# A change to a kernel

A Trainium2 kernel in raw Bass. Each change is traced through the code before it is run; then its result is given, and at the end why.

## The inputs

From the reference program:

~~~python
D_MODEL = 1024
BATCH = 1
SEQ = 256
DEPTH = 1
DEC_BATCH = 1
DEC_SEQ = 1024
PAST_LEN = 128
D_MIX = D_MODEL
POOL_WIDTH = D_MIX // 2
POOL_WINDOWS = (2, 4, 8, 16)
POOL_GROUP = POOL_WIDTH // len(POOL_WINDOWS)
MLSTM_WIDTH = D_MIX - POOL_WIDTH
MLSTM_HEADS = 4
MLSTM_HEAD_DIM = MLSTM_WIDTH // MLSTM_HEADS
CHUNK = 128
N_GATE_COLS = 4 * MLSTM_HEADS
OFF_POOL = 0
OFF_Q = OFF_POOL + POOL_WIDTH
OFF_K = OFF_Q + MLSTM_WIDTH
OFF_V = OFF_K + MLSTM_WIDTH
OFF_O = OFF_V + MLSTM_WIDTH
OFF_G = OFF_O + MLSTM_WIDTH
P_IN = OFF_G + N_GATE_COLS
N_GROUPS = 4
EXPERTS_PER_GROUP = 8
N_EXPERTS = N_GROUPS * EXPERTS_PER_GROUP
TOP_K_INNER = 2
D_EXPERT = D_MODEL // 2
MOE_BLOCK = 128
EPS = 1e-6
kernel_name = "hymba_pool_mlstm_hmoe_encoder"
_drawn_inputs = setup_inputs
def setup_inputs(seed: int = 0) -> dict:
    key = jax.random.key(seed)
    ks = jax.random.split(key, 20)
    f32 = jnp.float32
    nrm = lambda k, shape, s: jax.random.normal(k, shape, f32) * s
    H = MLSTM_HEADS
    i_bias = nrm(ks[6], (DEPTH, 2 * H), 0.1)
    f_bias = jnp.tile(jnp.linspace(3.0, 6.0, H, dtype=f32), 2)[None, :] + nrm(ks[7], (DEPTH, 2 * H), 0.1)
    return {
        "x_prompt": nrm(ks[0], (BATCH, SEQ, D_MODEL), 1.0),
        "x_sample": nrm(ks[1], (DEC_BATCH, DEC_SEQ, D_MODEL), 1.0),
        "norm1_g": 1.0 + nrm(ks[2], (DEPTH, D_MODEL), 0.05),
        "w_in": nrm(ks[3], (DEPTH, D_MODEL, P_IN), D_MODEL ** -0.5),
        "pool_w": nrm(ks[4], (DEPTH, len(POOL_WINDOWS), POOL_GROUP, POOL_GROUP), POOL_GROUP ** -0.5),
        "pool_scale": 1.0 + nrm(ks[5], (DEPTH, POOL_WIDTH), 0.1),
        "gate_b": jnp.concatenate([i_bias, f_bias], axis=-1),
        "head_norm_g": 1.0 + nrm(ks[8], (DEPTH, MLSTM_WIDTH), 0.05),
        "w_out": nrm(ks[9], (DEPTH, D_MIX, D_MODEL), D_MIX ** -0.5),
        "norm2_g": 1.0 + nrm(ks[10], (DEPTH, D_MODEL), 0.05),
        "router_group_w": nrm(ks[11], (DEPTH, D_MODEL, N_GROUPS), D_MODEL ** -0.5),
        "router_group_b": nrm(ks[12], (DEPTH, N_GROUPS), 0.01),
        "router_expert_w": nrm(ks[13], (DEPTH, D_MODEL, N_GROUPS, EXPERTS_PER_GROUP), D_MODEL ** -0.5),
        "router_expert_b": nrm(ks[14], (DEPTH, N_GROUPS, EXPERTS_PER_GROUP), 0.01),
        "expert_w_gate": nrm(ks[15], (DEPTH, N_EXPERTS, D_MODEL, D_EXPERT), D_MODEL ** -0.5),
        "expert_w_up": nrm(ks[16], (DEPTH, N_EXPERTS, D_MODEL, D_EXPERT), D_MODEL ** -0.5),
        "expert_w_down": nrm(ks[17], (DEPTH, N_EXPERTS, D_EXPERT, D_MODEL), D_EXPERT ** -0.5),
        "final_norm_g": 1.0 + nrm(ks[18], (D_MODEL,), 0.05),
    }
def setup_inputs(seed=0):
    import zlib
    import numpy as np
    out = dict(_drawn_inputs(seed))
    spreads = {}
    factors = {'router_group_b': 3.399, 'router_expert_b': 3.554}
    for name, (base, spread) in spreads.items():
        noise = np.random.default_rng([zlib.crc32(name.encode()), seed]).standard_normal(out[name].shape)
        drawn = base * np.exp(spread * noise) if base else spread * noise
        out[name] = __import__('jax').numpy.asarray(drawn.astype(out[name].dtype))
    for name, factor in factors.items():
        out[name] = (out[name] * factor).astype(out[name].dtype)
    return out
~~~

## The kernel

This version passes the check below. Parts that the changes do not touch are left out, as marked.

~~~python
from contextlib import ExitStack
import numpy as np
import concourse.bass as bass
from concourse import mybir
F32 = mybir.dt.float32
F32R = mybir.dt.float32r
BF16 = mybir.dt.bfloat16
I32 = mybir.dt.int32
ALU = mybir.AluOpType
ACT = mybir.ActivationFunctionType
AX = mybir.AxisListType
P = 128
KB = 1024
EPS = 1e-6
MASKED = -1e30
def build(nc, x_prompt, x_sample, norm1_g, w_in, pool_w, pool_scale, gate_b, head_norm_g, w_out,
          norm2_g, router_group_w, router_group_b, router_expert_w, router_expert_b,
          expert_w_gate, expert_w_up, expert_w_down, final_norm_g, y_prompt, y_sample):
    S0, D = x_prompt.shape[1:]
    S1 = x_sample.shape[1]
    T = S0 + S1
    NT = T // P
    C0 = S0 // P
    KD = D // P
    NG = pool_w.shape[1]
    WINDOWS = (2, 4, 8, 16)
    H = head_norm_g.shape[1] // P
    PW, MW = NG * P, H * P
    GR = router_group_w.shape[2]
    EPG = router_expert_w.shape[3]
    E = GR * EPG
    F = expert_w_gate.shape[3]
    KF = F // P
    NL = GR + E
# ... lines 35 to 45 left out
    units_dram = nc.dram_tensor("mlstm_units", (NT, H // 2, P, 5, 2, P), F32).ap()
    def tokens(t, a, b):
        return (a[0, t * P:(t + 1) * P, :] if t < C0 else b[0, (t - C0) * P:(t - C0 + 1) * P, :])
    base = (nc.sbuf_base + 63) // 64 * 64
    top = [base]
    def at(name, off, shape, dt):
        return nc.alloc_sbuf_tensor_at(name, shape, dt, offset=off)
    def const(name, shape, dt=F32):
        size = int(np.prod(shape[1:])) * (2 if dt == BF16 else 4)
        off = top[0]
        top[0] += (size + 31) // 32 * 32
        return at(name, off, shape, dt)
    ident = const("ident", [P, P])
    laterb = const("laterb", [P, P], BF16)
# ... lines 60 to 67 stand in the diff
    pscale = const("pscale", [P, NG])
    hgain = const("hgain", [P, H])
    gbias = const("gbias", [64, 2])
# ... lines 71 to 78 stand in the diff
    onec = const("onec", [P, 1])
    cols = const("cols", [P, NT, 3, 8])
    decay = const("decay", [P, 8, NT])
    stat = const("stat", [P, 4, NT])
    hstat = const("hstat", [P, 2, NT, H])
    slot_i = const("slot_i", [P, NT, 2], I32)
    entry = const("entry", [P, NT, 2], I32)
    swapped = const("swapped", [P, NT])
    turn_sizes = const("turn_sizes", [P, 2])
    ROWS = top[0]
# ... lines 89 to 91 left out
    rt = at("rt", ROWS + 8 * KB, [P, 512], F32)
# ... lines 93 to 96 left out
    rgs = const("rgs", [P, NT, GR])
    rd21 = const("rd21", [P, NT])
    wts = const("wts", [P, 4, NT])
    chosen = const("chosen", [P, NT, E], BF16)
    half_steps = const("half_steps", [1, 4], I32)
# ... lines 102 to 108 left out
    w_st = at("w_st", W0 + 32 * KB, [P, 2, KD, P], F32)
# ... lines 110 to 123 left out
    g_i, g_f, g_e, g_b, g_m = (at(n, A0 + 5 * KB * i, [64, T], F32)
# ... lines 125 to 127 left out
    END = V0 + 8 * KB
# ... lines 129 to 137 left out
    WGT_F, QI_F, WGT_B, QI_B, KEY_B = range(5)
    stages = [[(at(f"stage{i}", off, [P, 5, 2, P], F32), 0, 5)] for i, off in enumerate((V0, ROWS, ROWS2, W_ST))]
    stages.append([(at("stage4a", V0 + 5 * KB, [P, 3, 2, P], F32), 0, 3), (at("stage4b", W_ST + 5 * KB, [P, 2, 2, P], F32), 3, 5)])
    def stage_part(st, j):
        tile, first, _ = next(x for x in stages[st] if x[1] <= j < x[2])
# ... lines 143 to 159 left out
    xn2 = cbuf("xn2", [P, 2, D])
    x1T = cbuf("x1T", [P, KD, P])
    one_hot_rows = cbuf("one_hot_rows", [P, NT, P], BF16)
    x1 = at("x1", END - 4 * NT * D, [P, NT, D], F32)
    g2_b = at("g2_b", X0 + 72 * KB, [P, D], F32)
    og = at("og", X0 + 20 * KB, [P, 2, H, P], F32)
    sq_c = at("sq_c", X0 + 36 * KB, [P, D], F32)
# ... lines 167 to 173 left out
    gx = mbuf("gx", [P, 2, D])
# ... lines 175 to 190 left out
    gf_b = at("gf_b", ROWS + 4 * KB, [P, D], F32)
    N_ADDED = 5
    def spare(slot):
        return e_st[:, slot, :, :].rearrange("p a n -> p (a n)")
    def early_slot(t):
# ... lines 196 to 201 stand in the diff
    psum = nc.alloc_psum_tensor("psum", [P, 8, 512], F32)
    def two(i):
        return psum[:, i:i + 2, :]
    ctx = ExitStack()
    with ctx:
        ctx.enter_context(nc.allow_non_contiguous_dma(reason="one word to a partition"))
        def sem(name):
            return ctx.enter_context(nc.semaphore(name))
        consts_in, norms_in, table_set, rw_done = sem("consts_in"), sem("norms_in"), sem("table_set"), sem("rw_done")
        x_load = [sem(f"x_load{i}") for i in range(3)]
        w_load = [sem(f"w_load{i}") for i in range(2)]
# ... lines 213 to 227 stand in the diff
        masked, kq_ready, wgt_done, s_done = (sem(n) for n in ("masked", "kq_ready", "wgt_done", "s_done"))
        unit_in = [sem(f"unit_in{i}") for i in range(4)]
        rows_added = [sem(f"rows_added{i}") for i in range(NT // 2)]
        num_ready, kv_ready, rdn_done, state_done, h_done = (
            sem(n) for n in ("num_ready", "kv_ready", "rdn_done", "state_done", "h_done"))
        wo_load = [sem(f"wo_load{i}") for i in range(2)]
        wohi_done, wolo_done = sem("wohi_done"), sem("wolo_done")
        c_in = [sem(f"c_in{i}") for i in range(2)]
        xc_in = [sem(f"xc_in{i}") for i in range(2)]
        hsum_done, hss_done, hroot_done, hrecip_done, hn_done, hT_ready, mixf_done, mixhi_done, mixlo_done = (
            sem(n) for n in ("hsum_done", "hss_done", "hroot_done", "hrecip_done", "hn_done", "hT_ready", "mixf_done",
                             "mixhi_done", "mixlo_done"))
# ... lines 240 to 249 stand in the diff
        ehi_done, elo_done, piece_used, no_row, gx_zero, ext_ready, exhi_done, exlo_done = (
            sem(n) for n in ("ehi_done", "elo_done", "piece_used", "no_row", "gx_zero",
                             "ext_ready", "exhi_done", "exlo_done"))
        sg_done, h_ready, ht_ready, hthi_done, htlo_done, y_left, y_right, row_picked, row_placed = (
            sem(n) for n in ("sg_done", "h_ready", "ht_ready", "hthi_done", "htlo_done", "y_left", "y_right",
                             "row_picked", "row_placed"))
        y_out = [sem(f"y_out{i}") for i in range(2)]
# ... lines 257 to 263 left out
        U, G, U_LAST, O, K, Q, VV = 0, NG - 1, NG, NG + 1, NG + 1 + H, NG + 1 + 2 * H, NG + 1 + 3 * H
        NSL = VV + H
        COL = {U: 0, U_LAST: (NG - 1) * P, Q: PW, K: PW + MW, VV: PW + 2 * MW, O: PW + 3 * MW}
# ... lines 267 to 274 left out
        for first, count, kind in ((U_LAST, 1, "u"), (O, H, "o"), (K, H, "k"), (Q, H, "q")):
# ... lines 276 to 279 left out
        NPROJ = len(proj)
# ... lines 281 to 328 left out
        order = sorted(range(NT), key=complete_after)
# ... lines 330 to 348 left out
        def wait(eng, s, value):
            if not isinstance(value, int) or value >= 1:
                eng.wait_ge(s, value)
# ... lines 352 to 366 left out
        def gu_piece(i, c):
            if isinstance(i, int) and i == 0:
                return c, c, c % NRG, 1
            return 12 * i - 4 + c, (8 + c) % NST, (2 + c) % NRG, i + c // 4
# ... lines 371 to 374 left out
        @block.sync
        def _(sp):
            def slice_in(m):
# ... lines 378 to 384 stand in the diff
                                     w_in[0, :, c:c + H].rearrange("(p k) n -> p k n", k=KD)).then_inc(w_load[m % 2], 16)
                    return
                first = max(x for x in COL if x <= m)
                c = COL[first] + (m - first) * P
                sp.dma_start(w_st[:, m % 2, :, :],
                             w_in[0, :, c:c + P].rearrange("(p k) n -> p k n", k=KD)).then_inc(w_load[m % 2], 16)
            sp.dma_start(x_in[:, 0, :], tokens(0, x_prompt, x_sample)).then_inc(first_load, 16)
            sp.dma_start(g1_b[:, :], norm1_g[0:1, :].broadcast_to([P, D])).then_inc(norms_in, 16)
            slice_in(0)
# ... lines 394 to 400 stand in the diff
                    sp.dma_start(gbias[32 * d:32 * d + H, kind:kind + 1],
                                 gate_b[0:1, c:c + H].rearrange("a h -> h a")).then_inc(gbias_in, 16)
            slice_in(G)
            for dst, src in (
# ... lines 405 to 413 stand in the diff
                sp.dma_start(dst, src).then_inc(consts_in, 16)
            for m in range(G + 1, NSL - 2):
                slice_in(m)
                for kind, after, ready, rows in ((0, K + 1, rows_ready, negm_rows), (1, Q + 2, inter_done, inter_rows)):
# ... lines 418 to 449 left out
            def unit_load(n):
# ... lines 451 to 457 left out
                first, stop = (WGT_B, KEY_B + 1) if d else (WGT_F, QI_F + 1)
                parts = 2 * (stop - first)
                src = units_dram[ck, :, :, first:stop, :, :].rearrange("b p j h n -> p b (j h) n")
# ... lines 461 to 533 left out
            def gu_in(i, c):
                w = expert_w_up if c % 2 else expert_w_gate
                kk = 2 * (c // 2)
                piece_in(gu_piece(i, c), w[0, bass.ds(expert_at(i), 1), :, :]
# ... lines 538 to 540 left out
                         .rearrange("a (p k) n -> p (a k) n", k=KF)[:, c, :], False)
            sp.wait_ge(hss_done, NT)
# ... lines 543 to 549 stand in the diff
            for c in range(4, 6):
                gu_in(0, c)
# ... lines 552 to 591 left out
            for t in range(NT):
                sp.wait_ge(f_done, t + 1)
                sp.dma_start(tokens(t, y_prompt, y_sample), x1[:, t, :]).then_inc(f_out, 16)
            sp.wait_ge(f_out, 16 * NT)
        @block.gpsimd
        def _(pool):
            def x_in_tile(t):
                if t >= 3:
# ... lines 600 to 606 stand in the diff
                               pattern=[[-1, P]], channel_multiplier=1).then_inc(consts_done, 1)
            pool.wait_ge(x_load[1], 16)
            for t in range(2, NT):
# ... lines 610 to 616 stand in the diff
                pool.memset(tile, value).then_inc(pool_step, 1)
            pool.wait_ge(pool_step, 3)
            pool.affine_select(out=laterb[:, :], in_=laterb[:, :], compare_op=ALU.is_ge, fill=0.0, base=-1,
                               pattern=[[1, P]], channel_multiplier=-1).then_inc(consts_done, 1)
            for g, w in enumerate(WINDOWS):
                for j in range(w // 2):
                    pool.memset(edge[:, g, j:j + 1], w / (j + w // 2)).then_inc(edges_done, 1)
                for j in range(w // 2 - 1):
                    pool.memset(edge[:, g, 15 - j:16 - j], w / (j + 1 + w // 2)).then_inc(edges_done, 1)
# ... lines 626 to 650 stand in the diff
                dram = ogate_dram if kind == "o" else pooled_dram
                pool.wait_ge(ev_full, i + 1)
                pool.dma_start(dram[c * P:(c + 1) * P, a:a + n], ev[:, i % 4, 0:n]).then_inc(ev_out[i % 4], 16)
            pool.wait_ge(table_set, 16)
            for i in range(NB):
                pool.wait_ge(blk_in[stage_of(i)], stage_signals(stage_of(i), i + 1))
                for d, sign in enumerate((1, -1)):
                    logw = stage_part(stage_of(i), WGT_B if d else WGT_F)
                    ins = pool.affine_select(out=logw, in_=logw, compare_op=ALU.is_ge, fill=MASKED, base=0,
                                             pattern=[[0, 2], [sign, P]], channel_multiplier=-sign)
                ins.then_inc(masked, 1)
            def entries_out(i):
                pool.wait_ge(slots_done, 2 * i + 2)
                for k in range(2):
                    pool.indirect_dma_start(
# ... lines 666 to 674 stand in the diff
                                   xn2[:, i % 2, :]).then_inc(xn2_out[i % 2], 16)
                if i >= 1:
                    entries_out(i - 1)
            for i in range(2):
                pool.wait_ge(xn2_out[i], 32 * (NT // 2))
            def rows_in(i, b):
                wait(pool, ext_ready, 2 * i - 2)
# ... lines 682 to 694 left out
            def rows_out(i, b):
# ... lines 696 to 766 left out
        def _(pe):
# ... lines 768 to 903 left out
            def out_rows(t, half, first=0, stop=KD):
                if half == 0 and first == 0:
                    pe.wait_ge(mixlo_done, t + 1)
                    if t >= 2:
                        pe.wait_ge(x1_done, t - 1)
                for k in range(first, stop):
                    c = slice(half * 512, (half + 1) * 512)
                    last = product3(psum[:, 2 * (t % 2) + half, :], (mix_hi[t % 2][:, k, :], mix_lo[t % 2][:, k, :]),
# ... lines 912 to 924 stand in the diff
                if t >= 1:
                    pe.wait_ge(logits_taken, t)
                    pe.wait_ge(slots_done, 2 * t)
                else:
                    pe.wait_ge(rw_done, 1)
# ... lines 930 to 937 stand in the diff
                          stop=True).then_inc(rank_ready, 1)
            pe.wait_ge(wolo_done, KD)
            pe.wait_ge(h_done, NU - 1)
            pe.wait_ge(consts_done, N_CONST)
            def keep_busy(count):
                for n in range(count):
                    pe.matmul(psum[:, 4, :], mix_hi[1][:, n % KD, :], mix_hi[1][:, 0:4, :], start=True, stop=True)
            for t in range(NT - 1):
# ... lines 946 to 959 left out
                if t >= 1:
                    router(t - 1)
                out_rows(t, 1, 3, KD)
                if t == 0:
                    h_transposes(2)
            out_rows(NT - 1, 0, 0, 4)
            ranks(NT - 3)
# ... lines 967 to 983 stand in the diff
                last = pe.matmul(psum[:, 5, 0:E], onesb[:, :], chosen[:, t, :], start=(t == 0), stop=(t == NT - 1))
            last.then_inc(totals_ready, 1)
            keep_busy(8)
            pe.wait_ge(weights_step, 1)
            pe.transpose(psum[0:2 * NT, 7, 0:P], wts[:, 0:2, :].rearrange("p k t -> p (k t)"),
                         ident[:, :]).then_inc(weights_step, 1)
            keep_busy(12)
# ... lines 991 to 1077 left out
        def _(act):
            steps = [0]
            def link(ins):
                steps[0] += 1
                ins.then_inc(act_step, 1)
                act.wait_ge(act_step, steps[0])
# ... lines 1084 to 1098 left out
            def gate_columns():
                for b in range(4):
                    cs = min(3, NT - 3 * b)
                    for kind in range(3):
                        for d in range(2):
                            src = psum[:, 4 + b, 0:cs * 108].rearrange("p (c r) -> p c r", c=cs)
# ... lines 1105 to 1109 left out
            def take(n):
                kind, m, s = proj[n]
                a, length = SPANS[s]
                src = psum[:, n % 4, 0:length]
# ... lines 1114 to 1128 left out
                elif kind == "k":
                    if m == K and s == 0:
                        act.wait_ge(dec_ready, 1)
                        act.activation(inter_rows[0:64, :], g_e[:, :], ACT.Exp).then_inc(inter_done, 1)
                        gate_columns()
                    act.activation(kT[:, m - K, a:a + length], src, ACT.Copy, scale=float(P) ** -0.5).then_inc(act_took, 1)
                elif kind == "q":
                    act.activation(qT[:, m - Q, a:a + length], src, ACT.Copy).then_inc(act_took, 1)
                for m2 in parts_after.get(n, ()):
# ... lines 1138 to 1145 stand in the diff
                        i = place["a", g, s2]
                        ring_slot(i)
                        act.wait_ge(mixer_ready, 3 * g + s2 + 1)
                        act.activation(ev[:, i % 4, 0:SEGS[s2][1]], psum[:, 4 + (3 * g + s2) % 4, 0:SEGS[s2][1]],
                                       ACT.Copy, scale=pscale[:, g:g + 1]).then_inc(ev_full, 1)
# ... lines 1151 to 1162 left out
            def x_root(t):
# ... lines 1164 to 1167 left out
                act.activation(junk[:, :], x_in[:, t % 3, :], ACT.Square,
                               accum_out=stat[:, 0, t:t + 1]).then_inc(sq_done, 1)
                act.wait_ge(sq_done, t + 1)
                act.activation(stat[:, 1, t:t + 1], stat[:, 0, t:t + 1], ACT.Sqrt, bias=epsc[:, :],
                               scale=1.0 / D).then_inc(root_done, 1)
# ... lines 1173 to 1216 left out
            def norm_heads(i):
                act.wait_ge(hrecip_done, max(i, 1))
                t = order[i]
                for h in range(H):
                    ins = act.activation(h_fb[:, 0, t, h * P:(h + 1) * P], h_fb[:, 0, t, h * P:(h + 1) * P], ACT.Copy,
                                         scale=hstat[:, 1, i, h:h + 1])
# ... lines 1223 to 1230 left out
            for n in range(NU):
                step, d, ck = unit(n)
                act.wait_ge(rdn_done, n + 1)
                for h in range(H):
                    ins = act.activation(h_fb[:, d, ck, h * P:(h + 1) * P],
                                         psum[:, 4 * (n % 2) + h // 2, (h % 2) * (P + 1):(h % 2) * (P + 1) + P], ACT.Copy,
                                         scale=rdn[:, n % 2, h:h + 1])
# ... lines 1238 to 1253 left out
            def second_root(i):
# ... lines 1255 to 1258 left out
                act.activation(stat[:, 3, i:i + 1], stat[:, 2, i:i + 1], ACT.Sqrt, bias=epsc[:, :],
                               scale=1.0 / D).then_inc(x1root_done, 1)
            def x1T_part(i):
                act.wait_ge(x1T_ready, i + 1)
                if i >= 1:
                    act.wait_ge(logits_ready, i)
                for half in range(2):
                    ins = act.activation(x1T[:, 4 * half:4 * half + 4, :],
                                         psum[:, 5 + half, :].rearrange("p (k n) -> p k n", k=4), ACT.Copy)
                ins.then_inc(x1T_done, 1)
            def hi_part(piece):
                number, slot, r, loads = piece
                act.wait_ge(e_load[slot], 16 * loads)
                wait(act, piece_used, number - NRG + 1)
                act.activation(e_hi[:, r, :, :], e_st[:, slot, :, :], ACT.Copy).then_inc(ehi_done, 1)
            head_squares(2)
            head_roots(2, 3)
# ... lines 1276 to 1302 stand in the diff
                    act.activation(ex_hi[:, b, 4 * half:4 * half + 4, :],
                                   psum[:, 2 + half, :].rearrange("p (k n) -> p k n", k=4),
                                   ACT.Copy).then_inc(exhi_done, 1)
            def ht_hi_part(i, b):
                act.wait_ge(ht_ready, i + 1)
                act.activation(ht_hi[:, b, :, :], psum[:, 6, :].rearrange("p (k n) -> p k n", k=KF),
                               ACT.Copy).then_inc(hthi_done, 1)
# ... lines 1310 to 1368 left out
        def _(dve):
            steps = [0]
            def link(ins):
                steps[0] += 1
                ins.then_inc(dve_step, 1)
                dve.wait_ge(dve_step, steps[0])
# ... lines 1375 to 1619 left out
            def second_norm(i):
                b, t = i % 2, order[i]
                dve.wait_ge(x1root_done, i + 1)
                link(dve.reciprocal(stat[:, 3, i:i + 1], stat[:, 3, i:i + 1]))
                if i >= 2:
                    dve.wait_ge(xn2_out[b], 32 * (i // 2))
                if i == 0:
                    dve.wait_ge(norms_in, 32)
                dve.scalar_tensor_tensor(out=xn2[:, b, :], in0=x1[:, t, :], scalar=stat[:, 3, i:i + 1],
# ... lines 1629 to 1685 stand in the diff
                dve.tensor_tensor(e_lo[:, r, :, :], e_st[:, slot, :, :], e_hi[:, r, :, :].bitcast(F32),
                                  ALU.subtract).then_inc(elo_done, 1)
# ... lines 1688 to 1694 stand in the diff
                    mix(t + 1)
                if t >= 2:
                    list_rows(t - 2)
                if t >= 1:
# ... lines 1699 to 1716 stand in the diff
            def ex_lo_part(i, b):
                for half in range(2):
                    k = slice(4 * half, 4 * half + 4)
                    dve.wait_ge(exhi_done, 2 * i + 1 + half)
                    dve.tensor_tensor(ex_lo[:, b, k, :], psum[:, 2 + half, :].rearrange("p (k n) -> p k n", k=4),
                                      ex_hi[:, b, k, :].bitcast(F32), ALU.subtract).then_inc(exlo_done, 1)
# ... lines 1723 to 1752 left out
            link(dve.tensor_reduce(wts[:, 0, :], rgs[:, :, :], AX.X, ALU.add))
            link(dve.tensor_tensor(wts[:, 2, :], wts[:, 0, :], wts[:, 1, :], ALU.mult))
            link(dve.reciprocal(wts[:, 0, :], wts[:, 2, :]))
            link(dve.tensor_tensor(wts[:, 1, :], wts[:, 0, :], rd21[:, :], ALU.mult))
            link(dve.tensor_tensor(wts[:, 2, :], wts[:, 1, :], wts[:, 0, :], ALU.subtract))
            link(dve.tensor_tensor(wts[:, 2, :], wts[:, 2, :], swapped[:, :], ALU.mult))
# ... lines 1759 to 1765 stand in the diff
                    dve.wait_ge(weights_step, 2)
                    dve.tensor_copy(w_rows[:, :], psum[0:2 * NT, 7, 0:P]).then_inc(weights_step, 1)
            dve.memset(rows_to[:, NT * E:NT * E + 1], 2 * T).then_inc(no_row, 1)
# ... lines 1769 to 1836 left out
~~~

## The check

Each version is built for the chip and then run in the instruction-level simulator with its race detector on. The run must end, and the outputs must be finite and agree with the reference within bounds. A version can fail by a data race, a semaphore race, a deadlock, NaN or inf, wrong values, a read of memory that it has not written, or a refusal by the build. The simulator fills memory that was never written with NaN and refuses most reads of bytes that still belong to an earlier tile. The race detector takes semaphore waits and drains, with what follows from them, as order. Queue order serves between TensorE's matmuls and transposes, except in the row-tile case below; on another engine it does not order a compute instruction's write after an earlier compute instruction's read, whatever the distance. It also counts as data races, when nothing orders them, two engines on one PSUM bank and 32-partition quadrant, reads included; two matmuls from different row tiles of one tiling mode into one bank and quadrant; and two Pool instructions in which different Q7 cores both read or both write the same 16 partitions, the cores being counted from each operand's start partition. A wait on an engine's compute instruction covers its earlier compute instructions. Most reads of SBUF or PSUM bytes last written under another tensor's name are refused, padding included.

## Change 1, to the kernel above

~~~diff
--- before.py
+++ after.py
@@ -60,8 +60,7 @@
     onesb = const("onesb", [P, P], BF16)
     zero_row = const("zero_row", [64, P])
     slot_ramp = const("slot_ramp", [P, P], BF16)
-    token_parts = const("token_parts", [P, NT, 4], BF16)
-    part_sizes = const("part_sizes", [P, 4])
+    token_parts = const("token_parts", [P, NT, 2], BF16)
     first_row = const("first_row", [P, 1], I32)
     edge = const("edge", [P, NG, 16])
     wpool = const("wpool", [P, NG, P])
@@ -71,8 +70,8 @@
     rw = const("rw", [P, KD, NL])
     rbias = const("rbias", [P, NL])
     g2_cols = const("g2_cols", [P, KD])
-    ramp_i = const("ramp_i", [P, EPG + E], I32)
-    ramp = const("ramp", [P, EPG])
+    ramp_i = const("ramp_i", [P, 2 * E], I32)
+    ramp = const("ramp", [P, E])
     ebase = const("ebase", [P, E])
     rowval = const("rowval", [P, 2, NT], I32)
     epsc = const("epsc", [P, 1])
@@ -196,6 +195,7 @@
         return t - N_ADDED
     def late_slot(t):
         return (5 + t) % NST
+    LAST_ROUTED, LAST_OUT = 0, 2
     SQUARES = 3
     ON_PE = (2, 4, 5, 7, 8, 9)
     LATE_ORDER = (0, 2, 1, 3, 4, 5, 6, 7, 8, 9)
@@ -213,15 +213,15 @@
         ev_out = [sem(f"ev_out{i}") for i in range(4)]
         gbias_in = sem("gbias_in")
         small_done, first_load = sem("small_done"), sem("first_load")
-        pool_step, consts_done, bias_zero, edges_done, gate_slot_zero = (
-            sem(n) for n in ("pool_step", "consts_done", "bias_zero", "edges_done", "gate_slot_zero"))
+        pool_step, consts_done, gate_zeros, edges_done = (
+            sem(n) for n in ("pool_step", "consts_done", "gate_zeros", "edges_done"))
         sq_done, root_done, xn_done, xt_ready, xhi_done, xlo_done = (
             sem(n) for n in ("sq_done", "root_done", "xn_done", "xt_ready", "xhi_done", "xlo_done"))
         pads_zero, whi_done, wlo_done, proj_ready, act_took, gates_took, v_took = (
             sem(n) for n in ("pads_zero", "whi_done", "wlo_done", "proj_ready", "act_took", "gates_took", "v_took"))
         pooled, mixer_ready, ev_full = sem("pooled"), sem("mixer_ready"), sem("ev_full")
-        g_abs, g_exp, g_ln, rows_ready, turned, dec_ready, cols_done, v_ones, inter_done, rows_out = (
-            sem(n) for n in ("g_abs", "g_exp", "g_ln", "rows_ready", "turned", "dec_ready", "cols_done", "v_ones",
+        g_abs, g_ln, rows_ready, turned, dec_ready, cols_done, v_ones, inter_done, rows_out = (
+            sem(n) for n in ("g_abs", "g_ln", "rows_ready", "turned", "dec_ready", "cols_done", "v_ones",
                              "inter_done", "rows_out"))
         blk_in = [sem(f"blk_in{i}") for i in range(5)]
         blk_out = [sem(f"blk_out{i}") for i in range(5)]
@@ -240,10 +240,11 @@
         out_ready, x1_done, x1root_done, xn2_done, x1T_ready, x1T_done, logits_ready, logits_taken = (
             sem(n) for n in ("out_ready", "x1_done", "x1root_done", "xn2_done", "x1T_ready", "x1T_done", "logits_ready",
                              "logits_taken"))
+        x1root_recip = sem("x1root_recip")
         xn2_out = [sem(f"xn2_out{i}") for i in range(2)]
         list_out = [sem(f"list_out{i}") for i in range(2)]
-        chosen_done, rank_ready, slots_done, totals_ready, totals_read, wexp_done = (
-            sem(n) for n in ("chosen_done", "rank_ready", "slots_done", "totals_ready", "totals_read", "wexp_done"))
+        chosen_done, route_done, rank_ready, slots_done, totals_ready, totals_read, wexp_done = (
+            sem(n) for n in ("chosen_done", "route_done", "rank_ready", "slots_done", "totals_ready", "totals_read", "wexp_done"))
         e_load = [sem(f"e_load{i}") for i in range(NST)]
         first_rows, later_rows = sem("first_rows"), sem("later_rows")
         gx_load = [sem(f"gx_load{i}") for i in range(2)]
@@ -378,7 +379,7 @@
                 if m >= 2:
                     sp.wait_ge(wlo_done, m - 1)
                 if m == G:
-                    sp.wait_ge(gate_slot_zero, 1)
+                    sp.wait_ge(gate_zeros, 2)
                     for blk in range(4):
                         c = GATES + H * blk
                         sp.dma_start(w_st[:, m % 2, :, 32 * blk:32 * blk + H],
@@ -394,7 +395,7 @@
             sp.wait_ge(x_load[1], 16)
             slice_in(1)
             slice_in(2)
-            sp.wait_ge(bias_zero, 1)
+            sp.wait_ge(gate_zeros, 1)
             for d in range(2):
                 for kind in range(2):
                     c = kind * 2 * H + d * H
@@ -405,9 +406,9 @@
                 (wpool[:, :, :], pool_w[0].rearrange("g c e -> c g e")),
                 (pscale[:, :], pool_scale[0].rearrange("(g c) -> c g", c=P)),
                 (hgain[:, :], head_norm_g[0].rearrange("(h c) -> c h", c=P)),
-                (rw[:, :, 0:GR], router_group_w[0].rearrange("(p k) n -> p k n", k=KD)),
-                (rw[:, :, GR:NL], router_expert_w[0].rearrange("(p k) g e -> p k (g e)", k=KD)),
-                (g2_cols[:, :], norm2_g[0].rearrange("(p k) -> p k", k=KD)),
+                (rw[:, :, 0:GR], router_group_w[0].rearrange("(k p) n -> p k n", k=KD)),
+                (rw[:, :, GR:NL], router_expert_w[0].rearrange("(k p) g e -> p k (g e)", k=KD)),
+                (g2_cols[:, :], norm2_g[0].rearrange("(k p) -> p k", k=KD)),
                 (rbias[:, 0:GR], router_group_b[0:1, :].broadcast_to([P, GR])),
                 (rbias[:, GR:NL], router_expert_b[0:1].rearrange("a g e -> a (g e)").broadcast_to([P, E])),
             ):
@@ -543,7 +544,7 @@
             sp.wait_ge(mixf_done, NT)
             for c in range(4):
                 gu_in(0, c)
-            sp.wait_ge(out_ready, NT)
+            sp.wait_ge(out_ready, NT + 1)
             sp.wait_ge(x1root_done, NT)
             for i in range(2):
                 sp.wait_ge(xn2_out[i], 32 * (NT // 2))
@@ -600,7 +601,7 @@
                     pool.wait_ge(xn_done, t - 2)
                 pool.dma_start(x_in[:, t % 3, :], tokens(t, x_prompt, x_sample)).then_inc(x_load[t % 3], 16)
             x_in_tile(1)
-            pool.memset(gbias[:, :], 0.0).then_inc(bias_zero, 1)
+            pool.memset(gbias[:, :], 0.0).then_inc(gate_zeros, 1)
             pool.memset(ident[:, :], 0.0).then_inc(pool_step, 1)
             pool.wait_ge(pool_step, 1)
             pool.affine_select(out=ident[:, :], in_=ident[:, :], compare_op=ALU.not_equal, fill=1.0, base=0,
@@ -610,7 +611,7 @@
                 x_in_tile(t)
                 if t == 5:
                     pool.wait_ge(wlo_done, G - 1)
-                    pool.memset(w_st[:, G % 2, :, :], 0.0).then_inc(gate_slot_zero, 1)
+                    pool.memset(w_st[:, G % 2, :, :], 0.0).then_inc(gate_zeros, 1)
             pool.memset(zero_row[:, :], 0.0).then_inc(consts_done, 1)
             pool.memset(onesb[:, :], 1.0).then_inc(consts_done, 1)
             for tile, value in ((laterb[:, :], 1.0), (edge[:, :, :], 1.0)):
@@ -626,25 +627,22 @@
             pool.iota(rowval[:, :, :], pattern=[[T, 2], [P, NT]], base=0, channel_multiplier=1).then_inc(consts_done, 1)
             pool.iota(sentinel[:, :], pattern=[[0, E * CAP // 80 // P], [1, P]], base=2 * T,
                       channel_multiplier=0).then_inc(pool_step, 1)
-            pool.iota(ramp_i[:, 0:EPG], pattern=[[-1, EPG]], base=EPG, channel_multiplier=0).then_inc(pool_step, 1)
-            pool.iota(ramp_i[:, EPG:EPG + E].rearrange("p (g e) -> p g e", g=GR), pattern=[[1, GR], [GR, EPG]], base=0,
+            pool.iota(ramp_i[:, 0:E], pattern=[[-1, E]], base=E, channel_multiplier=0).then_inc(pool_step, 1)
+            pool.iota(ramp_i[:, E:2 * E].rearrange("p (g e) -> p g e", g=GR), pattern=[[1, GR], [GR, EPG]], base=0,
                       channel_multiplier=0).then_inc(pool_step, 1)
             pool.wait_ge(pool_step, 6)
-            pool.tensor_copy(ramp[:, :], ramp_i[:, 0:EPG]).then_inc(consts_done, 1)
-            pool.tensor_copy(ebase[:, :], ramp_i[:, EPG:EPG + E]).then_inc(consts_done, 1)
+            pool.tensor_copy(ramp[:, :], ramp_i[:, 0:E]).then_inc(consts_done, 1)
+            pool.tensor_copy(ebase[:, :], ramp_i[:, E:2 * E]).then_inc(consts_done, 1)
             pool.iota(slot_ramp_i[:, 0:P], pattern=[[E, P]], base=0, channel_multiplier=0).then_inc(pool_step, 1)
             pool.iota(slot_ramp_i[:, P:P + 1], pattern=[[0, 1]], base=0, channel_multiplier=1).then_inc(pool_step, 1)
             pool.wait_ge(pool_step, 8)
             pool.tensor_copy(slot_ramp[:, :], slot_ramp_i[:, 0:P]).then_inc(pool_step, 1)
-            pool.memset(token_parts[:, :, 3], 1.0).then_inc(pool_step, 1)
             for i in range(NT):
                 pool.tensor_copy(token_parts[:, i, 0:1], slot_ramp_i[:, P:P + 1])
-                pool.memset(token_parts[:, i, 1:2], float(order[i])).then_inc(pool_step, 1)
+                pool.memset(token_parts[:, i, 1:2], float(P * order[i] - 2 * T)).then_inc(pool_step, 1)
             for part, size in enumerate((float(T), -float(T))):
                 pool.memset(turn_sizes[:, part:part + 1], size).then_inc(pool_step, 1)
-            for part, size in enumerate((1.0, float(P), 0.0, -2.0 * T)):
-                pool.memset(part_sizes[:, part:part + 1], size).then_inc(pool_step, 1)
-            pool.wait_ge(pool_step, 26)
+            pool.wait_ge(pool_step, 21)
             pool.dma_start(list_dram.rearrange("(q n) a -> q (n a)", q=80), sentinel[:, :]).then_inc(table_set, 16)
             for i, (kind, c, s) in enumerate(ring):
                 a, n = SEGS[s]
@@ -666,9 +664,6 @@
                         out=list_dram, out_offset=bass.IndirectOffsetOnAxis(ap=slot_i[:, i, k:k + 1], axis=0),
                         in_=entry[:, order[i], k:k + 1], in_offset=None).then_inc(list_out[i % 2], 16)
             for i, t in enumerate(order):
-                if i == NT - 2:
-                    pool.wait_ge(hT_ready, NT)
-                    pool.memset(gx[:, :, :], 0.0).then_inc(gx_zero, 1)
                 pool.wait_ge(xn2_done, i + 1)
                 for copy in range(2):
                     pool.dma_start(xn2_dram[copy * T + t * P:copy * T + (t + 1) * P, :],
@@ -912,13 +907,17 @@
                                     (wo_hi[:, k, c], wo_lo[:, k, c]), k == 0, k == KD - 1)
                 if half == 1 and stop == KD:
                     last.then_inc(out_ready, 1)
+                if t == NT - 1 and half == 0 and stop == KD:
+                    last.then_inc(out_ready, 1)
+            def x1_transpose(t, k):
+                return pe.transpose(psum[:, 5 + k // 4, (k % 4) * P:(k % 4 + 1) * P],
+                                    x1[:, order[t], k * P:(k + 1) * P], ident[:, :])
             def x1_transposes(t):
                 pe.wait_ge(x1_done, t + 1)
                 if t >= 1:
                     pe.wait_ge(x1T_done, t)
                 for k in range(KD):
-                    last = pe.transpose(psum[:, 5 + k // 4, (k % 4) * P:(k % 4 + 1) * P], x1[:, order[t], k:D:KD],
-                                        ident[:, :])
+                    last = x1_transpose(t, k)
                 last.then_inc(x1T_ready, 1)
             def router(t):
                 pe.wait_ge(x1T_done, t + 1)
@@ -930,8 +929,15 @@
                 for k in range(KD):
                     last = pe.matmul(psum[:, 7, 0:NL], x1T[:, k, :], rw[:, k, :], start=(k == 0), stop=(k == KD - 1))
                 last.then_inc(logits_ready, 1)
+            def last_router(first, stop):
+                for k in range(first, stop):
+                    last = pe.matmul(psum[:, LAST_ROUTED, 0:NL], x1T[:, k, :], rw[:, k, :], start=(k == 0),
+                                     stop=(k == KD - 1))
+                if stop == KD:
+                    last.then_inc(logits_ready, 1)
             def ranks(t):
                 pe.wait_ge(chosen_done, t + 1)
+                wait(pe, slots_done, 2 * t)
                 for t2 in range(t):
                     pe.matmul(psum[:, 7, 64:64 + E], onesb[:, :], chosen[:, t2, :], start=(t2 == 0), stop=False)
                 pe.matmul(psum[:, 7, 64:64 + E], laterb[:, :], chosen[:, t, :], start=(t == 0),
@@ -967,17 +973,30 @@
             x1_transposes(NT - 2)
             out_rows(NT - 1, 0, 4, KD)
             router(NT - 2)
-            out_rows(NT - 1, 1)
-            keep_busy(4)
-            x1_transposes(NT - 1)
+            out_rows(NT - 1, 1, 0, 3)
+            pe.wait_ge(x1_done, NT)
+            pe.wait_ge(x1T_done, NT - 1)
+            for k in range(4):
+                last = x1_transpose(NT - 1, k)
+            last.then_inc(x1T_ready, 1)
+            out_rows(NT - 1, 1, 3, 6)
+            pe.wait_ge(x1T_done, NT)
+            last_router(0, 4)
+            out_rows(NT - 1, 1, 6, KD)
             ranks(NT - 2)
+            keep_busy(2)
+            pe.wait_ge(x1_done, NT + 1)
+            for k in range(4, KD):
+                last = x1_transpose(NT - 1, k)
+            last.then_inc(x1T_ready, 1)
             keep_busy(3)
-            router(NT - 1)
-            keep_busy(18)
+            pe.wait_ge(x1T_done, NT + 1)
+            last_router(4, KD)
+            keep_busy(16)
             ranks(NT - 1)
             pe.wait_ge(slots_done, 2 * NT - 1)
             for t in range(NT):
-                last = pe.matmul(psum[:, 7, 200:204], one_hot_rows[:, t, :], token_parts[:, t, :], start=(t == 0),
+                last = pe.matmul(psum[:, 7, 200:202], one_hot_rows[:, t, :], token_parts[:, t, :], start=(t == 0),
                                  stop=(t == NT - 1))
             last.then_inc(totals_ready, 1)
             for t in range(NT):
@@ -1138,8 +1157,7 @@
                     w_part(m2)
                 if proj[n - 2][0] == "g" and kind == "u" and proj[n - 1][0] == "u":
                     act.wait_ge(g_abs, 1)
-                    act.activation(g_e[:, :], g_e[:, :], ACT.Exp).then_inc(g_exp, 1)
-                    act.wait_ge(g_exp, 1)
+                    link(act.activation(g_e[:, :], g_e[:, :], ACT.Exp))
                     act.activation(g_e[:, :], g_e[:, :], ACT.Ln, bias=onec[0:64, :], scale=1.0).then_inc(g_ln, 1)
                 for g in mixer_after.get(n, ()):
                     for s2 in range(len(SEGS)):
@@ -1276,27 +1294,43 @@
             head_squares(3)
             head_roots(3, 4)
             norm_heads(2)
-            for t in range(NT + 1):
-                if t == NT:
-                    x1T_part(t - 1)
+            for t in range(NT):
                 if t >= 1:
                     second_root(t - 1)
                 if t + 1 < NT:
                     mix_hi_part(t + 1)
-                if 1 <= t < NT:
+                if t >= 1:
                     x1T_part(t - 1)
-                if t == NT:
-                    act.wait_ge(xn2_done, NT)
-                    for c in range(4):
-                        hi_part(gu_piece(0, c))
                 if t + 4 < NT:
                     head_squares(t + 4)
                     head_roots(t + 4, t + 5)
                 if t + 3 < NT:
                     norm_heads(t + 3)
-            act.wait_ge(chosen_done, NT)
+                if t == NT - 2:
+                    act.wait_ge(hT_ready, NT)
+                    act.activation(gx[:, :, :], onec[:, 0:1].unsqueeze(2).broadcast_to([P, 2, D]), ACT.Copy,
+                                   scale=0.0).then_inc(gx_zero, 1)
+            i, t = NT - 1, order[NT - 1]
+            act.wait_ge(x1_done, NT)
+            link(act.activation(sq_c[:, 0:512], x1[:, t, 0:512], ACT.Square, accum_out=stat[:, 0, i:i + 1]))
+            act.wait_ge(x1T_ready, NT)
+            act.wait_ge(logits_ready, i)
+            act.activation(x1T[:, 0:4, :], psum[:, 5, :].rearrange("p (k n) -> p k n", k=4),
+                           ACT.Copy).then_inc(x1T_done, 1)
+            link(act.activation(stat[:, 1, i:i + 1], stat[:, 0, i:i + 1], ACT.Copy, bias=EPS, scale=1.0 / D))
+            act.wait_ge(x1_done, NT + 1)
+            link(act.activation(sq_c[:, 512:D], x1[:, t, 512:D], ACT.Square, accum_out=stat[:, 2, i:i + 1]))
+            act.activation(stat[:, 3, i:i + 1], stat[:, 2, i:i + 1], ACT.Sqrt, bias=stat[:, 1, i:i + 1],
+                           scale=1.0 / D).then_inc(x1root_done, 1)
+            act.wait_ge(x1root_recip, 1)
+            act.activation(xn2[:, i % 2, :], xn2[:, i % 2, :], ACT.Copy, scale=stat[:, 3, i:i + 1]).then_inc(xn2_done, 1)
+            act.wait_ge(xn2_done, NT)
+            for c in range(4):
+                hi_part(gu_piece(0, c))
+            act.wait_ge(route_done, NT)
             act.activation(rgs[:, :, :], rgs[:, :, :], ACT.Exp)
             act.activation(rd21[:, :], rd21[:, :], ACT.Exp).then_inc(wexp_done, 1)
+            act.activation(wts[:, 3, 0:1], epsc[:, :], ACT.Silu)
             def ex_hi_part(i, b):
                 for half in range(2):
                     act.wait_ge(ext_ready, 2 * i + 1 + half)
@@ -1629,57 +1663,62 @@
                                          in1=g2_b[:, :], op0=ALU.mult, op1=ALU.mult).then_inc(xn2_done, 1)
             lg, el = rt[:, 16:16 + GR], rt[:, 16 + GR:16 + NL]
             gtop, gr, etop, er, etop2, er2 = (rt[:, 52 + i:53 + i] for i in range(6))
-            eq, oh_g, oh_e = rt[:, 60:68], rt[:, 68:72], rt[:, 72:88]
-            esel, esel2 = rt[:, 88:96], rt[:, 96:104]
-            emask, both, prod, rank = rt[:, 128:160], rt[:, 160:224], rt[:, 224:288], rt[:, 288:320]
-            slot_f = rt[:, 320:322]
-            def first_max(values, n, top, key, one_hot):
+            eq, barred = rt[:, 64:96], rt[:, 96:100]
+            eopen, eopen2 = rt[:, 104:136], rt[:, 136:168]
+            both, prod, rank = rt[:, 168:232], rt[:, 232:296], rt[:, 296:328]
+            slot_f = rt[:, 328:330]
+            def first_max(values, n, top, key):
                 link(dve.tensor_reduce(top, values, AX.X, ALU.max))
-                link(dve.scalar_tensor_tensor(out=eq[:, 0:n], in0=values, scalar=top, in1=ramp[:, EPG - n:EPG],
+                link(dve.scalar_tensor_tensor(out=eq[:, 0:n], in0=values, scalar=top, in1=ramp[:, E - n:E],
                                               op0=ALU.is_ge, op1=ALU.mult))
                 link(dve.tensor_reduce(key, eq[:, 0:n], AX.X, ALU.max))
-                link(dve.tensor_scalar(one_hot, ramp[:, EPG - n:EPG], key, None, ALU.is_equal))
-            def route(t):
+            def logits(t):
                 dve.wait_ge(logits_ready, t + 1)
                 wait(dve, chosen_done, t)
-                dve.scalar_tensor_tensor(out=rt[:, 16:16 + NL], in0=psum[:, 7, 0:NL], scalar=stat[:, 3, t:t + 1],
+                src = psum[:, LAST_ROUTED if t == NT - 1 else 7, 0:NL]
+                dve.scalar_tensor_tensor(out=rt[:, 16:16 + NL], in0=src, scalar=stat[:, 3, t:t + 1],
                                          in1=rbias[:, :], op0=ALU.mult, op1=ALU.add).then_inc(logits_taken, 1)
                 dve.wait_ge(logits_taken, t + 1)
-                first_max(lg, GR, gtop, gr, oh_g)
-                dve.tensor_scalar(rgs[:, order[t], :], lg, gtop, None, ALU.subtract)
-                by_group = emask.rearrange("p (g e) -> p g e", g=GR)
-                link(dve.tensor_tensor(by_group, el.rearrange("p (g e) -> p g e", g=GR),
-                                       oh_g.unsqueeze(2).broadcast_to([P, GR, EPG]), ALU.mult))
-                link(dve.tensor_reduce(esel, emask.rearrange("p (g e) -> p e g", g=GR), AX.X, ALU.add))
-                first_max(esel, EPG, etop, er, oh_e[:, 0:EPG])
-                link(dve.scalar_tensor_tensor(out=esel2, in0=oh_e[:, 0:EPG], scalar=MASKED, in1=esel,
+            def choose(t):
+                first_max(lg, GR, gtop, gr)
+                link(dve.tensor_scalar(barred, ramp[:, E - GR:E], gr, MASKED, ALU.not_equal, ALU.mult))
+                link(dve.tensor_tensor(eopen.rearrange("p (g e) -> p g e", g=GR), el.rearrange("p (g e) -> p g e", g=GR),
+                                       barred.unsqueeze(2).broadcast_to([P, GR, EPG]), ALU.add))
+                first_max(eopen, E, etop, er)
+                link(dve.tensor_scalar(both[:, 0:E], ramp[:, :], er, None, ALU.is_equal))
+                link(dve.scalar_tensor_tensor(out=eopen2, in0=both[:, 0:E], scalar=MASKED, in1=eopen,
                                               op0=ALU.mult, op1=ALU.add))
-                first_max(esel2, EPG, etop2, er2, oh_e[:, EPG:2 * EPG])
+                first_max(eopen2, E, etop2, er2)
+                link(dve.tensor_scalar(both[:, E:2 * E], ramp[:, :], er2, None, ALU.is_equal))
+                dve.tensor_tensor(chosen[:, t, :], both[:, 0:E], both[:, E:2 * E], ALU.add).then_inc(chosen_done, 1)
+            def route_rest(t):
                 swap = swapped[:, order[t]:order[t] + 1]
                 link(dve.tensor_tensor(swap, er2, er, ALU.is_gt))
+                dve.tensor_scalar(rgs[:, order[t], :], lg, gtop, None, ALU.subtract)
                 dve.scalar_tensor_tensor(out=entry[:, order[t], :], in0=turn_sizes[:, :], scalar=swap,
                                          in1=rowval[:, :, order[t]], op0=ALU.mult, op1=ALU.add)
-                dve.tensor_tensor(rd21[:, order[t]:order[t] + 1], etop2, etop, ALU.subtract)
-                for k in range(2):
-                    ins = dve.tensor_tensor(both[:, k * E:(k + 1) * E].rearrange("p (g e) -> p g e", g=GR),
-                                            oh_g.unsqueeze(2).broadcast_to([P, GR, EPG]),
-                                            oh_e[:, k * EPG:(k + 1) * EPG].unsqueeze(1).broadcast_to([P, GR, EPG]),
-                                            ALU.mult)
-                link(ins)
-                dve.tensor_tensor(chosen[:, t, :], both[:, 0:E], both[:, E:2 * E], ALU.add).then_inc(chosen_done, 1)
-            def list_rows(t):
+                dve.tensor_tensor(rd21[:, order[t]:order[t] + 1], etop2, etop, ALU.subtract).then_inc(route_done, 1)
+            def route(t):
+                logits(t)
+                choose(t)
+                route_rest(t)
+            def list_rank(t):
                 dve.wait_ge(rank_ready, t + 1)
                 wait(dve, slots_done, 2 * t)
                 link(dve.scalar_tensor_tensor(out=rank, in0=psum[:, 7, 64:64 + E], scalar=float(E), in1=ebase[:, :],
                                               op0=ALU.mult, op1=ALU.add))
-                dve.tensor_copy(token_parts[:, t, 2:3], both[:, E:E + 1])
                 dve.scalar_tensor_tensor(out=one_hot_rows[:, t, :], in0=slot_ramp[:, :], scalar=rank[:, 0:1],
                                          in1=chosen[:, t, 0:1].broadcast_to([P, P]), op0=ALU.is_equal,
                                          op1=ALU.mult).then_inc(slots_done, 1)
+            def list_slots(t):
+                dve.wait_ge(route_done, t + 1)
                 link(dve.tensor_tensor(prod.rearrange("p (k e) -> p k e", k=2), both.rearrange("p (k e) -> p k e", k=2),
                                        rank.unsqueeze(1).broadcast_to([P, 2, E]), ALU.mult))
                 link(dve.tensor_reduce(slot_f, prod.rearrange("p (k e) -> p k e", k=2), AX.X, ALU.add))
                 dve.tensor_copy(slot_i[:, t, :], slot_f).then_inc(slots_done, 1)
+            def list_rows(t):
+                list_rank(t)
+                list_slots(t)
             def lo_part(piece):
                 number, slot, r, _ = piece
                 dve.wait_ge(ehi_done, number + 1)
@@ -1688,7 +1727,20 @@
             dve.wait_ge(consts_done, N_CONST)
             for i in (2, 3):
                 head_reciprocal(i, i, i + 1)
-            for t in range(NT + 1):
+            def last_residual(half):
+                t, c = order[NT - 1], slice(512 * half, 512 * half + 512)
+                dve.wait_ge(out_ready, NT + half)
+                if half == 0:
+                    dve.wait_ge(xc_in[(NT - 1) % 2], 16 * ((NT - 1) // 2 + 1))
+                dve.tensor_tensor(x1[:, t, c], x1[:, t, c], psum[:, LAST_OUT + half, :],
+                                  ALU.add).then_inc(x1_done, 1)
+            def last_gain(half):
+                b, t, c = (NT - 1) % 2, order[NT - 1], slice(512 * half, 512 * half + 512)
+                dve.wait_ge(x1_done, NT + half)
+                if half == 0:
+                    dve.wait_ge(xn2_out[b], 32 * ((NT - 1) // 2))
+                return dve.tensor_tensor(xn2[:, b, c], x1[:, t, c], g2_b[:, c], ALU.mult)
+            for t in range(NT):
                 if t >= 1:
                     residual(t - 1)
                 if t + 1 < NT:
@@ -1699,18 +1751,33 @@
                     second_norm(t - 1)
                 if t + 1 < NT:
                     mix_lo_part(t + 1)
+                if t == NT - 1:
+                    last_residual(0)
+                    last_gain(0)
                 if t >= 1:
                     route(t - 1)
                 if t + 4 < NT:
                     head_reciprocal(t + 4, t + 4, t + 5)
-            list_rows(NT - 1)
+            i = NT - 1
+            last_residual(1)
+            last_gain(1)
+            dve.wait_ge(x1T_ready, NT + 1)
+            dve.tensor_copy(x1T[:, 4:KD, :], psum[:, 6, :].rearrange("p (k n) -> p k n", k=4)).then_inc(x1T_done, 1)
+            dve.wait_ge(x1root_done, NT)
+            dve.reciprocal(stat[:, 3, i:i + 1], stat[:, 3, i:i + 1]).then_inc(x1root_recip, 1)
+            list_rows(NT - 2)
+            dve.wait_ge(x1root_recip, 1)
+            logits(i)
+            choose(i)
+            route_rest(i)
+            list_rank(i)
             dve.wait_ge(totals_ready, 1)
-            link(dve.tensor_tensor(rt[:, 324:328], psum[:, 7, 200:204], part_sizes[:, :], ALU.mult))
-            link(dve.tensor_reduce(rt[:, 328:329], rt[:, 324:328], AX.X, ALU.add))
-            dve.tensor_scalar(first_row[:, :], rt[:, 328:329], 2.0 * T, None, ALU.add).then_inc(totals_read, 1)
+            link(dve.tensor_reduce(rt[:, 330:331], psum[:, 7, 200:202], AX.X, ALU.add))
+            dve.tensor_scalar(first_row[:, :], rt[:, 330:331], 2.0 * T, None, ALU.add).then_inc(totals_read, 1)
+            list_slots(i)
             dve.wait_ge(totals_ready, 2)
-            link(dve.tensor_reduce(rt[0:1, 330:331], psum[0:1, 5, 0:E], AX.X, ALU.max))
-            link(dve.tensor_scalar(half_steps[0:1, 1:2], rt[0:1, 330:331], -1.0, None, ALU.add))
+            link(dve.tensor_reduce(rt[0:1, 331:332], psum[0:1, 5, 0:E], AX.X, ALU.max))
+            link(dve.tensor_scalar(half_steps[0:1, 1:2], rt[0:1, 331:332], -1.0, None, ALU.add))
             link(dve.tensor_scalar(half_steps[0:1, 2:3], half_steps[0:1, 1:2], 7, None, ALU.logical_shift_right))
             dve.tensor_scalar(half_steps[0:1, 0:1], half_steps[0:1, 2:3], 4, None,
                               ALU.logical_shift_left).then_inc(totals_read, 1)
@@ -1759,7 +1826,7 @@
             link(dve.tensor_tensor(wts[:, 0, :], wts[:, 0, :], wts[:, 2, :], ALU.add))
             dve.tensor_tensor(wts[:, 1, :], wts[:, 1, :], wts[:, 2, :], ALU.subtract).then_inc(weights_step, 1)
             link(dve.memset(w_row[:, :], 0.0))
-            dve.wait_ge(pool_step, 27)
+            dve.wait_ge(pool_step, 22)
             for c in range(4):
                 lo_part(gu_piece(0, c))
                 if c == 1:
~~~

### Trace

1. Hunks in order.
   - Constants: `token_parts` goes to 2 columns, `part_sizes` goes, `ramp_i` becomes 2E wide and `ramp` E wide. `LAST_ROUTED, LAST_OUT = 0, 2` is new.
   - Semaphores: `gate_zeros` merges two, `g_exp` goes, `x1root_recip` and `route_done` are new.
   - SP: new `gate_zeros` waits, (k p) layouts for `rw` and `g2_cols`, `out_ready` NT+1.
   - Pool: iotas and `pool_step` counts change, and the `gx` memset leaves.
   - PE: contiguous x1 transposes, last tile split in halves, router in bank 0.
   - ACT: `link` for Exp, `gx` zeroing, last-tile root and scaling, a `Silu`.
   - DVE: 32-wide routing in `rt`, `list_rank`/`list_slots`, last residual and gain, totals.

2. Constants. In bytes per partition, rounded to 32: `token_parts` 96 to 64, `part_sizes` -32, `ramp_i` 160 to 256, `ramp` 32 to 128. Net growth is 128 bytes. The full space total cannot be formed; the growth is small.

3. `gate_zeros`. Pool's first increment is the `gbias` memset and the second is the `w_st` memset, both from one engine in order. SP waits 1 before the `gbias` loads and 2 before slice G. The value 1 can only come from the first memset.

4. `pool_step`. ident gives 1, laterb and edge 3, three iotas 6, two iotas 8, the slot_ramp copy 9, ten loop memsets 19, two turn sizes 21. `wait_ge(pool_step, 21)` matches. The later 27 to 22 keeps the same one further increment. The removed operations signalled `pool_step` only, so `consts_done` keeps its count. The unsignalled token copy is covered by the memset after it.

5. Layout. Transpose k now takes x1 columns kP to kP+127, so x1T partition p holds d = kP+p. `rw` and `g2_cols` use "(k p)", the same d.

6. First-row value. With T=1280, token_parts[1] = 128*order - 2560 = 128*(order-20), from -2560 to -1408, exact in bf16; column 0 is at most 127. The sum plus 2T is the token, or 2560 where no row matches. Of the two dropped columns one had size 0.0 and the other's -2T now stands in token_parts[1], so nothing is lost.

7. Routing values. `ramp` holds 32..1, and `ramp[:, E-GR:E]` holds 4..1. `barred` is 0 for the chosen group and -1e30 elsewhere. `eopen` keeps eight logits. Key er marks the first maximum, and `both` its one-hot. Adding MASKED there removes it, and seven finite logits remain for er2. `er2 > er` means a lower second index, as before. The rt slices are 64:96, 96:100, 104:136, 136:168, 168:232, 232:296, 296:328, 328:330, 330 and 331: disjoint.

8. Does `logits(t+1)` overwrite lg while `rgs` still reads it? `chosen_done` now fires before `route_rest`, so `wait(dve, chosen_done, t)` does not cover it. In trip t, however, `list_rows(t-2)` comes first and `list_slots` does `wait_ge(route_done, t-1)`, which covers tile t-2's reads before `route(t-1)`. At t=2, route_done 1 precedes `route(1)`. At the end, `list_rows(8)` waits route_done 9 before `logits(9)`. Closed, and `both` with it: the linked `prod` ends its reads before the next `choose`.

9. Outside readers of the routing results: `entries_out(i)` waits slots_done 2i+2, issued after route_done; ACT's Exp waits route_done 10. The writes to `rgs`, `entry` and `rd21` precede or carry route_done, so both readers are ordered.

10. Bank 7. `ranks(t)` now waits slots_done 2t, so rank t-1 has been read, and chosen_done t+1 means logits t have been taken. For t=9 that is slots_done 18, reached by `list_slots(8)` before `logits(9)`. Totals wait for 19, after the rank read. DVE then waits totals_ready 1 before reading columns 200:202.

11. Last-tile PE banks. t=9 uses banks 2 and 3, agreeing with LAST_OUT=2. Half 0 raises out_ready to 10 and half 1 to 11; DVE reads bank 2 after 10 and bank 3 after 11. PE meanwhile writes banks 3, 5, 0, 7 and 4. Bank 0 last held tile 8's output, whose residual finished at x1_done 9, and PE has waited for 10. Bank 0's group is split around other banks' groups; the Trainium skill's PSUM page says a first matmul clears bits only in its own bank, so the sum survives.

12. x1T halves. x1T_done is 9 after tile 8. PE transposes into bank 5, giving x1T_ready 10. ACT waits that and logits_ready 9, then writes x1T[0:4], giving x1T_done 10. PE runs k 0..3 and later transposes into bank 6, giving x1T_ready 11. DVE copies bank 6 to x1T[4:8], giving 11. The two engines' increments are chained through PE, so no wait is ambiguous. Router(8)'s reads precede both writes.

13. Can the tail deadlock?
   - DVE: out_ready 10 (before PE's router(8)), logits_ready 9, out_ready 11, x1T_ready 11, x1root_done 10, rank_ready 9.
   - PE: x1_done 10, x1T_done 10, out_ready 11, then chosen_done 9 (route(8), before `last_residual(1)`), x1_done 11, x1T_done 11.
   - ACT: x1_done 10, x1T_ready 10, x1_done 11, x1root_recip 1.
   Each producer stands before its consumer and no cycle appears.

14. stat[1] = sum0/D + EPS, then Sqrt(sum2/D + stat[1]), each step before the Sqrt linked; this is the full mean. DVE's reciprocal waits x1root_done 10. ACT scales xn2 in place after x1root_recip, which also covers both gains. `last_gain` waits xn2_out[1] 128, four outputs of that buffer at 32 each. The tenth xn2_done now comes from ACT after DVE's nine, ordered through x1root_recip. DVE's `logits(9)` waits x1root_recip before using stat[3].

15. `gx` zeroing on ACT. onec [P,1] becomes [P,1,1], broadcast to [P,2,D]; Copy with scale 0.0 gives 0. It waits hT_ready 10, the wait Pool had, after `mix_hi_part(9)`, which PE's transposes had to feed anyway. Could it now race with a former owner of those bytes, or with Pool's gather? The overlay of `gx` and the body of `rows_in` are left out; `gx_zero` still names the event. No printed line shows a conflict.

16. Remaining places. The Exp now goes through `link`, which waits. `wts[:, 3, 0:1]` takes a Silu of epsc; the printed readers use rows 0 to 2, and the PE transpose takes 0:2. SP's waits (out_ready 11, x1root_done 10, full xn2_out) cover the later last-tile reads of the output weights and g2_b and the writes of sq_c.

17. Forecast: a pass. The riskiest new access is the overwrite of lg after the early `chosen_done`, closed by `dve.wait_ge(route_done, t + 1)` in `list_slots`. The moved `gx` zeroing, whose neighbours are unprinted, carries most of the remaining doubt.

Verdict before the run: it passes the check (chance of passing: 77 in 100).

### Result

The version passed the check. It also gave the right result on a Trainium2 chip.

## Why change 1 passed

A near version was refused by the build:

~~~text
ValueError: I-8092: both tensor inputs of this Vector instruction are in PSUM, and the engine takes the second as zeros. Copy one of them to SBUF first
  line 1902, in kernel: r = _run(nc, [arrays], core_ids=[0])
~~~

From that version to this one:

~~~diff
--- before.py
+++ after.py
@@ -1682,5 +1682,5 @@
             def choose(t):
                 first_max(lg, GR, gtop, gr)
-                link(dve.tensor_scalar(barred, ramp[:, E - GR:E], gr, MASKED, ALU.is_lt, ALU.mult))
+                link(dve.tensor_scalar(barred, ramp[:, E - GR:E], gr, MASKED, ALU.not_equal, ALU.mult))
                 link(dve.tensor_tensor(eopen.rearrange("p (g e) -> p g e", g=GR), el.rearrange("p (g e) -> p g e", g=GR),
                                        barred.unsqueeze(2).broadcast_to([P, GR, EPG]), ALU.add))
@@ -1773,10 +1773,10 @@
             list_rank(i)
             dve.wait_ge(totals_ready, 1)
-            dve.scalar_tensor_tensor(out=first_row[:, :], in0=psum[:, 7, 200:201], scalar=2.0 * T, in1=psum[:, 7, 201:202],
-                                     op0=ALU.add, op1=ALU.add).then_inc(totals_read, 1)
+            link(dve.tensor_reduce(rt[:, 330:331], psum[:, 7, 200:202], AX.X, ALU.add))
+            dve.tensor_scalar(first_row[:, :], rt[:, 330:331], 2.0 * T, None, ALU.add).then_inc(totals_read, 1)
             list_slots(i)
             dve.wait_ge(totals_ready, 2)
-            link(dve.tensor_reduce(rt[0:1, 330:331], psum[0:1, 5, 0:E], AX.X, ALU.max))
-            link(dve.tensor_scalar(half_steps[0:1, 1:2], rt[0:1, 330:331], -1.0, None, ALU.add))
+            link(dve.tensor_reduce(rt[0:1, 331:332], psum[0:1, 5, 0:E], AX.X, ALU.max))
+            link(dve.tensor_scalar(half_steps[0:1, 1:2], rt[0:1, 331:332], -1.0, None, ALU.add))
             link(dve.tensor_scalar(half_steps[0:1, 2:3], half_steps[0:1, 1:2], 7, None, ALU.logical_shift_right))
             dve.tensor_scalar(half_steps[0:1, 0:1], half_steps[0:1, 2:3], 4, None,
~~~

The total behind `first_row` is where a compact edit breaks. PE leaves two partial sums in `psum[:, 7, 200:202]`, and DVE must add both and then 2T. The PSUM page of the Trainium skill decides it: a VectorE instruction takes at most one tensor input from PSUM, and given two it reads the second as zeros and reports no error. The build's message states the same rule.

The near version gave one `scalar_tensor_tensor` `in0=psum[:, 7, 200:201]` and `in1=psum[:, 7, 201:202]`, and the build refused it. On a chip, by the page, the result would keep only the partition part plus 2560 and lose `P * order - 2 * T`, giving wrong values in `first_row` (not run).

This version uses `dve.tensor_reduce(rt[:, 330:331], psum[:, 7, 200:202], AX.X, ALU.add)`, a single PSUM tensor covering both columns. Its result goes to SBUF through `link`, and `tensor_scalar` then adds 2.0 * T from SBUF. Column 331 serves the later maximum, so the two totals do not share a word. The other DVE instructions in the diff that read PSUM take one PSUM tensor each; among them `logits` adds `rbias`, `list_rank` adds `ebase`, and `last_residual` adds x1.

The trace in hindsight. The forecast was right. Step 8 did most of the work for ordering, closing the early `chosen_done` through the `route_done` wait; steps 10 to 13 closed the banks and the tail. Recounts agree: `pool_step` 21, 128 bytes of growth, `out_ready` 11, `slots_done` 18 and 19.

The place the near version exposed was missed. Step 10 stops at the wait before "reading columns 200:202" and never asks how many PSUM tensors the DVE instruction takes. Step 15 rested on left-out lines for `gx`; the passing run settles that doubt for the check.

To carry over. When a change folds a reduction of PSUM columns into fewer VectorE instructions, count the PSUM tensor inputs of each instruction: two slices of one bank are still two, while one slice spanning both columns is one.
